# A change to a kernel

A Trainium2 kernel in raw Bass. Each change is traced through the code before it is run; then its result is given, and at the end why.

## The inputs

From the reference program:

~~~python
D_MODEL = 1024
BATCH = 1
SEQ = 512
DEPTH = 1
GLA_HEADS = 4
GLA_DK_HEAD = 64
GLA_DV_HEAD = 128
GLA_DK = GLA_HEADS * GLA_DK_HEAD
GLA_DV = GLA_HEADS * GLA_DV_HEAD
GLA_GATE_RANK = 16
GLA_GATE_TAU = 16.0
GLA_CHUNK = 64
SWA_Q_HEADS = 8
SWA_KV_HEADS = 2
SWA_HEAD_DIM = 64
SWA_WINDOW = 128
SWA_BLOCK = 128
SWA_Q_DIM = SWA_Q_HEADS * SWA_HEAD_DIM
SWA_KV_DIM = SWA_KV_HEADS * SWA_HEAD_DIM
POOL_GROUPS = 4
POOL_GROUP_DIM = 128
POOL_DIM = POOL_GROUPS * POOL_GROUP_DIM
POOL_WINDOWS = (2, 4, 8, 16)
N_BRANCHES = 3
D_FF = 2816
CONV_WIDTH = 3
RMS_EPS = 1e-6
SPLIT_SIZES = (GLA_DK, GLA_DK, GLA_DV, GLA_GATE_RANK, GLA_DV,
               SWA_Q_DIM, SWA_KV_DIM, SWA_KV_DIM,
               POOL_DIM,
               N_BRANCHES * D_MODEL)
N_IN = sum(SPLIT_SIZES)
SPLIT_POINTS = tuple(int(v) for v in np.cumsum(SPLIT_SIZES)[:-1])
DEPTH_2 = 2
CHUNK = 64
QBLOCK = 128
N_A = DEPTH_2 // 2
N_B = DEPTH_2 - N_A
FOX_HEADS = 16
FOX_HEAD_DIM = 64
MLA_HEADS = 16
CONV_W = 3
def setup_inputs(seed=0):
    out = dict(first_inputs(seed))
    for name, value in second_inputs(seed + 1).items():
        if name != "x":
            out[name + "_2"] = value
    return out
def setup_inputs(seed=0):
    import zlib
    import numpy as np
    out = dict(_drawn_inputs(seed))
    spreads = {}
    factors = {'gla_b_gate': 2.723,
     'swa_sinks': 6.131,
     'ffn_conv_b': 6.574,
     'fox_norm_2': 8.0,
     'kv_in_norm_2': 8.0,
     'kv_norm_2': 8.0,
     'mla_norm_2': 8.0,
     'q_norm_2': 8.0,
     'ffn_norm_2': 7.84,
     'ffn_conv_b_2': 8.0,
     'final_norm_2': 2.839}
    for name, (base, spread) in spreads.items():
        noise = np.random.default_rng([zlib.crc32(name.encode()), seed]).standard_normal(out[name].shape)
        drawn = base * np.exp(spread * noise) if base else spread * noise
        out[name] = __import__('jax').numpy.asarray(drawn.astype(out[name].dtype))
    for name, factor in factors.items():
        out[name] = (out[name] * factor).astype(out[name].dtype)
    return out
~~~

## The kernel

This version passes the check below. Parts that the changes do not touch are left out, as marked.

~~~python
from contextlib import ExitStack
import numpy as np
import concourse.bass as bass
from concourse import mybir
ALU = mybir.AluOpType
ACT = mybir.ActivationFunctionType
AX = mybir.AxisListType
F32 = mybir.dt.float32
F32R = mybir.dt.float32r
BF16 = mybir.dt.bfloat16
U8 = mybir.dt.uint8
P = 128
T = 512
# ... lines 14 to 51 left out
ROWS = ((1, 384, 128), (2, 0, 256), (1, 0, 384), (0, 0, 512))
BANK_START = (False, True, True, True)
BY_BANK = ((3,), (2, 0), (1,))
COLS = ((0, 0, 512), (1, 0, 384), (2, 0, 256), (1, 384, 128))
# ... lines 56 to 138 left out
for _chunk in linear_plan():
    for _group, _, _first, _blocks, _col in _chunk:
# ... lines 141 to 147 left out
PIECES = [-(-max(col + blocks * P for _, _, _, blocks, col in chunk) // PIECE) for chunk in CHUNK_PARTS]
# ... lines 149 to 151 left out
    bank, prior, last, turn = {}, {}, {}, 0
# ... lines 153 to 178 left out
def on_chip_model(nc, xT, weights, params, consts, masks16, masks8, gate_up, pool_w, rope, resets, outT):
    with ExitStack() as ctx:
        def sem(name):
            return ctx.enter_context(nc.semaphore(name))
# ... lines 183 to 236 left out
        QT = tmp("QT", [P, 2 * T])
# ... lines 238 to 276 left out
        FB = nc.alloc_sbuf_tensor_at("FB", [P, KD, T], F32, offset=hh_at)
# ... lines 278 to 285 left out
        KA = fox("KA", [P, 2, 2, 2, T], F32R)
        QFULL = fox("QFULL", [P, T])
        KFULL = fox("KFULL", [P, T])
        FP = fox("FP", [P, 2, 5 * 2 * P])
        FPT = fox("FPT", [P, 2, 5 * 2 * P])
        foh_at = fox.at
        FOH = fox("FOH", [P, KD, T], F32R)
        FOL = fox("FOL", [P, KD, T], F32R)
        CUM = fox("CUM", [P, T])
        VST = fox("VST", [P, 2, NT, P])
        FZ = nc.alloc_sbuf_tensor_at("FZ", [P, 2, T], F32, offset=foh_at)
        ONES = nc.alloc_sbuf_tensor_at("ONES", [P, T], F32, offset=foh_at + 2 * T * 4)
        CUMH = over("CUMH", [P, T], foh_at + 3 * T * 4, F32R)
        CUML = over("CUML", [P, T], foh_at + 4 * T * 4, F32R)
        mla = Region(arena)
        CQH = mla("CQH", [P, QLORA_K, T], F32R)
        CQL = mla("CQL", [P, QLORA_K, T], F32R)
        LH = mla("LH", [P, LORA_K, T], F32R)
        LL = mla("LL", [P, LORA_K, T], F32R)
        KRH = mla("KRH", [P, T], F32R)
        KRS = over("KRS", [P, T], mla.at - T * 4)
        KRF = over("KRF", [P, T], mla.at)
        KRL = mla("KRL", [P, T], F32R)
        CS = mla("CS", [P, 2, T])
        QNH = mla("QNH", [P, 2, T], F32R)
        QNF = over("QNF", [P, 2, T], mla.at)
        QNL = mla("QNL", [P, 2, T], F32R)
        KNH = mla("KNH", [P, 2, T], F32R)
        KNF = over("KNF", [P, 2, T], mla.at)
        KNL = mla("KNL", [P, 2, T], F32R)
        QRHL = mla("QRHL", [P, 2, T], F32R)
        MV = mla("MV", [P, NT, 2 * P])
        MP = mla("MP", [P, 2, 5 * 2 * P])
        mol_at = mla.at
        MOL = mla("MOL", [P, MLA_H, T], F32R)
        MPT = mla("MPT", [P, 5 * 2 * P])
        RSTDK = over("RSTDK", [P, T], poolw_at)
        MOH = nc.alloc_sbuf_tensor_at("MOH", [P, MLA_H, T], F32R, offset=hh_at)
        QRS = nc.alloc_sbuf_tensor_at("QRS", [P, T], F32, offset=sq_at)
        RT = nc.alloc_sbuf_tensor_at("RT", [P, T], F32, offset=sq_at + T * 4)
        TURNED = nc.alloc_sbuf_tensor_at("TURNED", [P, T], F32, offset=sumsq_at)
        CKV = nc.alloc_sbuf_tensor_at("CKV", [P, LORA_K, T], F32, offset=mol_at)
        CQ = nc.alloc_sbuf_tensor_at("CQ", [P, QLORA_K, T], F32, offset=mol_at + LORA_K * T * 4)
        HMH = over("HMH", [P, KD, T], mol_at + 8 * T * 4, F32R)
        HML = over("HML", [P, KD, T], mol_at - 8 * T * 4, F32R)
        HUH = over("HUH", [P, KD, T], arena, F32R)
        HUL = over("HUL", [P, KD, T], arena + KD * T * 4, F32R)
        ACTH2 = over("ACTH2", [P, KF, T], arena + 2 * KD * T * 4, F32R)
        ACTL2_PARTS = [over("ACTL20", [P, 2 * KD, T], hh_at, F32R),
                       over("ACTL21", [P, KF - 2 * KD, T], arena + (2 * KD + KF) * T * 4, F32R)]
        def as_tiles(*tensors):
            return [t[:, j, :] for t in tensors for j in range(t.shape[1])]
        H = (as_tiles(HH), as_tiles(HL))
        H_OF = {"mla": (as_tiles(HMH), as_tiles(HML)), "ffnpre2": (as_tiles(HUH), as_tiles(HUL))}
        ACTS = [(as_tiles(ACTH), as_tiles(ACTL))] * 2 + [(as_tiles(ACTH2), as_tiles(*ACTL2_PARTS))]
        assert max(r.at for r in (mix, tmp, ffn, fox, mla)) <= arena + ARENA
        ps = ctx.enter_context(nc.psum_tensor("ps", [P, 8, T], F32))
        EX = ps[:, 6:8, :].rearrange("p a t -> p (a t)")
        par_in, w_in, x_in = sem("par_in"), [sem(f"w_in{s}") for s in range(RING)], [sem(f"x_in{n}") for n in range(KD // 2)]
        const_in = sem("const_in")
        w_hi, w_lo = sem("w_hi"), sem("w_lo")
        lin_done, drained = sem("lin_done"), sem("drained")
        h_hi, h_lo, sq_done, sumsq, cleared = sem("h_hi"), sem("h_lo"), sem("sq_done"), sem("sumsq"), sem("cleared")
        stat_done, ln_done, rstd_done, x_done = sem("stat_done"), sem("ln_done"), sem("rstd_done"), sem("x_done")
        col_done, col_read = sem("col_done"), sem("col_read")
        g_l, g_z, g_act, g_dve = sem("g_l"), sem("g_z"), sem("g_act"), sem("g_dve")
        g_ex, g_dec, g_lev, g_s, g_sel = sem("g_ex"), sem("g_dec"), sem("g_lev"), sem("g_s"), sem("g_sel")
        g_kd, g_kt, g_kdt, g_ds, g_st, g_qe = (sem(n) for n in ("g_kd", "g_kt", "g_kdt", "g_ds", "g_st", "g_qe"))
        g_o, g_sq, g_ss, g_ln, g_rg, g_silu, g_r, g_hi = (
            sem(n) for n in ("g_o", "g_sq", "g_ss", "g_ln", "g_rg", "g_silu", "g_r", "g_hi"))
        s_s, s_m, s_e, s_p, s_t, s_turned, s_o, s_hi, s_y, s_dve = (
            sem(n) for n in ("s_s", "s_m", "s_e", "s_p", "s_t", "s_turned", "s_o", "s_hi", "s_y", "s_dve"))
        p_dve, p_d, p_o, p_hi, p_y = (sem(n) for n in ("p_dve", "p_d", "p_o", "p_hi", "p_y"))
        gated, mer_dve, merged, merged_tiles = (sem(n) for n in ("gated", "mer_dve", "merged", "merged_tiles"))
        tap, conv_done, act_done, ffn_dve, acts = (sem(n) for n in ("tap", "conv_done", "act_done", "ffn_dve", "acts"))
        post_dve = sem("post_dve")
        a_s, a_m, a_e, a_p, a_t, a_pt, a_o, a_hi, a_rs = (
            sem(n) for n in ("a_s", "a_m", "a_e", "a_p", "a_t", "a_pt", "a_o", "a_hi", "a_rs"))
        f_act, f_dve, f_qk, f_v, f_y = (sem(n) for n in ("f_act", "f_dve", "f_qk", "f_v", "f_y"))
        fq_hi, fk_hi, f_cum = (sem(n) for n in ("fq_hi", "fk_hi", "f_cum"))
# ... lines 366 to 372 stand in the diff
        SQ_AT, HH_AT, STAT_AT = {}, {}, {}
        n_sq = n_hh = 0
        for k, (site, squares, tiles) in enumerate(
                [("mixpre", 8, 8), ("mixpost", 8, 0), ("ffnpre0", 8, 8), ("ffnpost", 8, 0), ("fox", 8, 8),
                 ("ffnpre1", 8, 8), ("kvin", 8, 8), ("kvn", 2, 0), ("mla", 0, 8), ("qn", 6, 0), ("ffnpre2", 8, 8),
                 ("final", 8, 0)]):
            SQ_AT[site], HH_AT[site] = n_sq, n_hh
            n_sq, n_hh = n_sq + squares, n_hh + tiles
        for k, site in enumerate(["mixpre", "mixpost", "ffnpre0", "ffnpost", "fox", "ffnpre1", "kvin", "kvn", "qn",
                                  "ffnpre2", "final"]):
            STAT_AT[site] = k
        SITES = list(STAT_AT)
        def par(name, at=0, n=1):
            return PAR[:, bass.ds(PARAM[name] + at, n)]
        def con(name, n=1, at=0):
            return CON[:, CONST[name] + at:CONST[name] + at + n]
        ident, ones = con("ident", P), con("ones", P)
        def tile(t, j):
            return t[:, bass.ds(j, 1), :].rearrange("p a n -> p (a n)")
        TOKEN_HALVES = (slice(0, T // 2), slice(T // 2, T))
        LAST_BANK, HALF_SUM = (BANK[f"down2.{KD - 1}"], 5), (7, 6)
        def chunk_cols(c):
            return max(col + blocks * P for _, _, _, blocks, col in CHUNK_PARTS[c])
        class Steps:
            def __init__(self, eng, s, start=0):
                self.eng, self.s, self.n = eng, s, start
            def __call__(self, ins):
                self.n = self.n + 1
                ins.then_inc(self.s, 1)
                self.eng.wait_ge(self.s, self.n)
        block = ctx.enter_context(nc.Block())
        @block.sync
        def _(sp):
            def fetch(c):
                slot, cols = c % RING, chunk_cols(c)
                sp.dma_start(RAW[:, slot, 0:cols],
                             weights[c:c + 1, :, 0:cols].rearrange("a p n -> (a p) n")).then_inc(w_in[slot], 16)
            sp.dma_start(PAR[:, 0:PARAM["conv0"]], params[:, 0:PARAM["conv0"]]).then_inc(par_in, 16)
            for n in range(KD // 2):
                sp.dma_start(X[:, 2 * n:2 * n + 2, :], xT[:, 2 * n:2 * n + 2, :]).then_inc(x_in[n], 16)
                fetch(n)
            sp.dma_start(CON[:, :], consts).then_inc(const_in, 16)
            sp.dma_start(M16F[:, :], masks16).then_inc(const_in, 16)
            sp.dma_start(M8F[:, :], masks8).then_inc(const_in, 16)
            sp.dma_start(GUP[0:16, :], gate_up).then_inc(const_in, 16)
            sp.dma_start(RESET[:, :], resets).then_inc(const_in, 16)
            sp.dma_start(PAR[:, PARAM["conv0"]:NPARAM], params[:, PARAM["conv0"]:NPARAM]).then_inc(const_in, 16)
            sp.dma_start(POOLW[:, :, :], pool_w).then_inc(const_in, 16)
            for c in range(RING, CHUNKS):
                sp.wait_ge(lin_done, FREED[c - RING])
                fetch(c)
                if c == chunk_of("kr"):
                    sp.wait_ge(drained, DRAIN["down1.7"])
                    sp.dma_start(CS[:, :, :], rope).then_inc(cs_in, 16)
            for n, half in enumerate(TOKEN_HALVES):
                for j in range(0, KD, 2):
                    sp.wait_ge(out_ready, n * KD + j + 2)
                    sp.dma_start(outT[:, j:j + 2, half], X[:, j:j + 2, half]).then_inc(out_done, 16)
            sp.wait_ge(out_done, 16 * KD)
        @block.gpsimd
        def _(pool):
            for c in range(CHUNKS):
                slot, cols = c % RING, chunk_cols(c)
                pool.wait_ge(w_hi, c + 1)
                for first in range(0, cols, PIECE):
                    w = slice(first, min(first + PIECE, cols))
                    pool.tensor_tensor(WLO[:, slot, w], RAW[:, slot, w], WHI[:, slot, w].bitcast(F32), ALU.subtract
                                       ).then_inc(w_lo, 1)
        @block.tensor
        def _(pe):
            def split_mm(out, wh, wl, hh, hl, first, last):
                pe.matmul(out, wh, hh, start=first, stop=False)
                pe.matmul(out, wh, hl, start=False, stop=False)
                return pe.matmul(out, wl, hh, start=False, stop=last)
            seen = [0]
            def weights_ready(c, end):
                pieces = LO_AT[c] + -(-end // PIECE)
                if pieces > seen[0]:
                    pe.wait_ge(w_lo, pieces)
                    seen[0] = pieces
# ... lines 453 to 511 left out
            def gla_scores(level):
                if level:
                    pe.wait_ge(g_lev, level)
                for pair in range(2):
                    if level:
                        pe.wait_ge(g_sel, 4 * (level - 1) + 2 * pair + 2)
                    for n in range(pair * 2, pair * 2 + 2):
                        for a in range(2):
                            for v in range(2):
                                rows = slice(v * 64, v * 64 + 64)
                                if level:
                                    at = slice(a * T + n * P, a * T + (n + 1) * P)
                                    k_, q_ = KT[rows, at], QT[rows, at]
# ... lines 525 to 536 left out
                                          KT[:, a * T + n * P:a * T + (n + 1) * P], ident)
                mm.then_inc(g_kt, 1)
            def gla_states():
                pe.wait_ge(g_kdt, 2)
                for c in range(NCHUNK - 1):
                    rows, n = slice(c % 2 * 64, c % 2 * 64 + 64), c // 2
                    for h in range(GLA_H):
                        mm = pe.matmul(ps[h % 2 * 64:h % 2 * 64 + 64, 2 + 2 * (h // 2) + c % 2, c // 2 * P:(c // 2 + 1) * P],
                                       KDT[rows, n, h * 64:(h + 1) * 64], GV[rows, n, h * P:(h + 1) * P],
                                       start=True, stop=True)
                mm.then_inc(g_ds, 1)
            def gla_outputs():
                pe.wait_ge(g_st, 2 * (NCHUNK - 1))
                pe.wait_ge(g_qe, 1)
                for a in range(2):
                    for h in (2 * a, 2 * a + 1):
                        for n in range(NT):
                            pe.matmul(ps[:, 2 + h, n * P:(n + 1) * P], GV[:, n, h * P:(h + 1) * P],
                                      ATT[:, h % 2 * 2 + n // 2, n % 2 * 2 + a, :], start=n == 0, stop=False,
                                      skip_group_check=True)
                    for c in range(1, NCHUNK):
                        for h in (2 * a, 2 * a + 1):
                            rows = slice(h % 2 * 64, h % 2 * 64 + 64)
                            mm = pe.matmul(ps[:, 2 + h, c * 64:(c + 1) * 64], SALL[rows, a, c, :],
                                           QT[rows, a * T + c * 64:a * T + (c + 1) * 64], start=False,
                                           stop=c == NCHUNK - 1, skip_group_check=True)
                    mm.then_inc(g_o, 2)
            def gla_sum(h):
                pe.wait_ge(g_sq, h + 1)
                if h == 1:
                    pe.wait_ge(p_y, 4)
                if h >= 2:
                    pe.wait_ge(g_ln, h - 1)
                pe.matmul(ps[:, 6 + h % 2, :], ones, SQ[:, h % 2, :], start=True, stop=True).then_inc(g_ss, 1)
            def pool_mix(g):
                pe.wait_ge(p_d, g + 1)
                if g:
                    pe.wait_ge(p_y, g)
                pe.matmul(ps[:, 7, :], POOLW[:, g, :], DIFF[:, g % 2, :], start=True, stop=True).then_inc(p_o, 1)
            def swa_scores(n):
                pe.wait_ge(s_turned, 4 * n) if n else pe.wait_ge(g_hi, 4 * GLA_H)
                for h in range(SWA_H):
                    for b in range(2):
                        at = (h % 2 * 2 + b) * P
                        pe.matmul(ps[:, 2 + h // 2, at:at + P], M16[:, 0:P],
                                  M16[:, (2 if b else 1 if n else 3) * P:][:, 0:P],
                                  start=h % 2 + b == 0, stop=False, skip_group_check=True)
                for h in (0, 4, 1, 5, 2, 6, 3, 7):
                    v, g = h // SWA_G, h % SWA_G
                    rows = slice(v * 64, v * 64 + 64)
                    keys = 2 if n else 1
                    mm = pe.matmul(ps[:, 2 + h // 2, h % 2 * 256 + (2 - keys) * P:h % 2 * 256 + 256],
                                   FT[rows, F_SQ + g, n * P:(n + 1) * P],
                                   FT[rows, F_SK, (n + 1 - keys) * P:(n + 1) * P], start=False, stop=True,
                                   skip_group_check=True)
                mm.then_inc(s_s, 1)
            def swa_turn(n):
                pe.wait_ge(s_p, n + 1)
                for b in range(0 if n else 1, 2):
                    for v in range(2):
                        for g in range(4):
                            mm = pe.transpose(ps[:, 2 + 2 * b + v, g * P:(g + 1) * P],
                                              SP[:, SWA_G * v + g, b * P:(b + 1) * P], ident)
                mm.then_inc(s_t, 1)
            def swa_weigh(n):
                pe.wait_ge(s_turned, 4 * n + 4)
                pe.wait_ge(s_y, n) if n else pe.wait_ge(g_ln, GLA_H)
                for b in range(0 if n else 1, 2):
                    for v in range(2):
                        mm = pe.matmul(ps[v * 64:v * 64 + 64, 6, :], SV[:, n - 1 + b, v * 64:v * 64 + 64],
                                       SPT[:, 2 * b + v, :], start=b == 0 or n == 0, stop=b == 1)
                mm.then_inc(s_o, 1)
            def gate(b, j):
                group(f"g{b}.{j}", *H)
            def branch(b, j):
                if j == 0:
                    if b == POOL:
                        pe.wait_ge(p_y, 4)
                    elif b == SWA:
                        pe.wait_ge(s_y, NT)
# ... lines 617 to 622 stand in the diff
            pe.wait_ge(const_in, 7 * 16)
            stats("mixpre", 8)
            group("q0", *H)
            group("q1", *H)
            pe.wait_ge(drained, DRAIN["k1"])
            for a in range(2):
                mm = pe.matmul(ps[:, 2 + a, :], GUP[0:16, a * P:(a + 1) * P], FT[0:16, F_LOW, :], start=True, stop=True)
            mm.then_inc(g_l, 1)
            by_token_scale("mixpre")
            pe.wait_ge(g_z, 2)
            for at in range(NT):
                for r in range(NT):
                    token_part(f"v.{r}", at, 512, *H, KD, (r,))
            pe.wait_ge(drained, DRAIN["v.3"])
            gla_scores(0)
            group("pu0", *H)
            gla_scores(1)
            group("pu1", *H)
            gla_scores(2)
            group("pu2", *H)
            gla_scores(3)
            group("pu3", *H)
            gla_scores(4)
            token_part("sv", 0, P, *H, KD, range(NT))
            gla_scores(5)
            group("sq0", *H)
            gla_scores(6)
            group("sq1", *H)
            gla_turn_keys()
            group("sq2", *H)
            gla_states()
            group("sq3", *H)
            group("r0", *H)
            pool_mix(0)
            group("r1", *H)
            pool_mix(1)
            group("r2", *H)
            pool_mix(2)
            group("r3", *H)
            gla_outputs()
            pool_mix(3)
            gate(POOL, 0)
            gla_sum(0)
            gla_sum(1)
            gate(POOL, 1)
            gla_sum(2)
            gla_sum(3)
            branch(POOL, 0)
            branch(POOL, 1)
            gate(POOL, 2)
            gate(POOL, 3)
            branch(POOL, 2)
            swa_scores(0)
            gate(POOL, 4)
            gate(POOL, 5)
            swa_turn(0)
            branch(POOL, 3)
            swa_weigh(0)
            swa_scores(1)
            branch(POOL, 4)
            gate(POOL, 6)
            branch(POOL, 5)
            swa_turn(1)
            branch(POOL, 6)
            swa_weigh(1)
            swa_scores(2)
            gate(POOL, 7)
            gate(SWA, 0)
            swa_turn(2)
            branch(POOL, 7)
            swa_weigh(2)
            swa_scores(3)
            gate(SWA, 1)
            gate(SWA, 2)
            swa_turn(3)
            gate(SWA, 3)
            swa_weigh(3)
            gate(SWA, 4)
            for j in range(KD):
                if j >= 3:
# ... lines 703 to 742 left out
            def turn(n, B, probs):
                pe.wait_ge(a_p, n + 1)
                for bank, tiles in ((0, (0,)), (1, (1, 3)), (2, (2,))):
                    for j in tiles:
                        _, col, _ = COLS[j]
                        for i in range(j, NT):
                            rb, rc, _ = ROWS[i]
# ... lines 750 to 768 left out
            def fox_scores(p, h):
                B, r = 2 + 3 * h, p % 2
                for i in (3, 2, 0, 1):
                    bank, col, _ = ROWS[i]
# ... lines 773 to 835 left out
            def mla_scores(n):
# ... lines 837 to 839 left out
                for i in (3, 2, 0, 1):
                    bank, col, _ = ROWS[i]
# ... lines 842 to 907 left out
            for n, half in enumerate(TOKEN_HALVES):
                for c, first, blocks, _ in PARTS[last]:
# ... lines 910 to 921 left out
        def _(act):
# ... lines 923 to 929 left out
            def apart():
                act.sem_inc(waited, 1)
# ... lines 932 to 948 left out
            def fb_square(stage, j, site):
                if j < KD - 1:
                    product(f"{stage}.{j}")
                    square(j, j % 2, tile(FB, j), site)
# ... lines 953 to 960 left out
            act.activation(RSTD[:, 0:1], SUMSQ[:, 0:1], ACT.Square).then_inc(warm, 1)
            act.wait_ge(warm, 1)
# ... lines 963 to 1144 left out
            act.activation(WARM[:, :], con("one"), ACT.Exp).then_inc(warm, 1)
            act.wait_ge(warm, 2)
# ... lines 1147 to 1232 left out
                mla_exp(b)
                casts(chunk_of(f"qr.{p + 1}") + RING)
                mla_turned(a)
                casts(chunk_of(f"qn.{a + 2}") + RING)
                rotated_hi(p + 1)
                query_hi(a + 2)
                key_hi(a + 2)
                key_hi(b + 2)
                casts(chunk_of(f"kn.{b + 2}") + RING)
                mla_out(a)
                mla_turned(b)
                query_hi(b + 2)
                casts(chunk_of(f"qn.{b + 2}") + RING)
                mla_out(b)
            def last_pair(p):
                a, b = 2 * p, 2 * p + 1
                mla_exp(a)
                mla_exp(b)
                casts(chunk_of(f"mv{p}.0") + RING)
                mla_turned(a)
                casts(chunk_of("mlao.0", 0) + RING)
                mla_out(a)
                casts(chunk_of("mlao.1", 0) + RING)
                mla_turned(b)
                mla_out(b)
            key_hi(0)
            key_hi(1)
            casts(chunk_of("qn.1"))
            rotated_hi(0)
            query_hi(0)
            casts(chunk_of("qn.1") + 1)
            query_hi(1)
            casts(chunk_of("qn.1") + 3)
            for p in range(MLA_H // 2 - 1):
                mla_pair(p)
            last_pair(MLA_H // 2 - 1)
            for j in range(KD):
                casts(chunk_of(f"mlao.{j}") + 3)
                product(f"mlao.{j}")
                h_tile(j, j % 2, "ffnpre2", "ffnpre2")
            root("ffnpre2", D, RSTD)
            ffn(2, lambda j: square(j, j % 2, tile(X, j), "final"))
            act.wait_ge(sumsq, SQ_AT["final"] + KD - 1)
            for n, half in enumerate(TOKEN_HALVES):
                act.wait_ge(half_x, n + 1)
                act.activation(SQ[:, 1, half], X[:, KD - 1, half], ACT.Square).then_inc(half_sq, 1)
                act.wait_ge(half_sum, n + 1)
                act.activation(RSTD[:, half], ps[:, HALF_SUM[n], half], ACT.Ln, bias=con("eps"), scale=1.0 / D).then_inc(half_ln, 1)
                act.wait_ge(half_ln, n + 1)
                act.activation(RSTD[:, half], RSTD[:, half], ACT.Exp, scale=-0.5).then_inc(half_rstd, 1)
                if n == 0:
                    act.activation(WARM[:, :], con("one"), ACT.Ln).then_inc(last_table, 1)
            act.wait_ge(last_table, 1)
        @block.vector
        def _(dve):
            dve.sem_inc(sumsq, 2)
            dve.sem_inc(acts, 1)
            dve.sem_inc(f_y, 1)
            dve.sem_inc(m_y, 2)
            clears = [0]
            def mul(out, a, b):
                return dve.tensor_tensor(out, a, b, ALU.mult)
            def stt(out, a, scalar, b, op0, op1):
                return dve.scalar_tensor_tensor(out, a, scalar, b, op0, op1)
            def clear_sum(site):
                if STAT_AT[site]:
                    dve.wait_ge(stat_done, STAT_AT[site])
                dve.memset(SUMSQ[:, :], 0.0).then_inc(cleared, 1)
                dve.wait_ge(cleared, STAT_AT[site] + 1)
            def add_square(j, slot, site):
                dve.wait_ge(sq_done, j + (SQ_AT[site] + 1))
                dve.wait_ge(sumsq, j + (SQ_AT[site] + 2))
                dve.tensor_tensor(SUMSQ[:, :], SUMSQ[:, :], SQ[:, slot, :], ALU.add).then_inc(sumsq, 1)
            def lo_tile(j, gain, site):
                dve.wait_ge(h_hi, j + (HH_AT[site] + 1))
                hi, lo = H_OF.get(site, H)
                stt(lo[j], tile(X, j), par(gain, j), hi[j].bitcast(F32), ALU.mult, ALU.subtract).then_inc(h_lo, 1)
            def scale_known(site):
                dve.wait_ge(rstd_done, STAT_AT[site] + 1)
            def each_tile(body, n=KD):
# ... lines 1313 to 1318 stand in the diff
                dve.wait_ge(x_in[n], 16)
                for j in (2 * n, 2 * n + 1):
                    lo_tile(j, "mixpre", "mixpre")
                for j in (2 * n, 2 * n + 1):
                    add_square(j, j % 2, "mixpre")
            dve.wait_ge(const_in, 16 * 7)
            dve.tensor_copy(M8[:, :], M8F[:, :])
            dve.tensor_copy(M16[:, :], M16F[:, :])
            scale_known("mixpre")
            def drain(name, out, factor=None):
                dve.wait_ge(lin_done, DONE[name])
                if factor is None:
                    mul(out, ps[:, BANK[name], :], RSTD[:, :]).then_inc(drained, 1)
                else:
                    stt(out, ps[:, BANK[name], :], factor, RSTD[:, :], ALU.mult, ALU.mult).then_inc(drained, 1)
            def drain_rows(name, out, r, rcol):
                dve.wait_ge(lin_done, DONE[name])
                dve.tensor_scalar(out, ps[:, BANK[name], :], rcol[:, r:r + 1], None, ALU.mult).then_inc(drained, 1)
            def col_scale(count):
                dve.wait_ge(col_done, count)
                dve.tensor_copy(RCOL[:, :], ps[:, 7, 0:NT]).then_inc(col_read, 1)
                dve.wait_ge(col_read, count)
            def drain_by_token(name, out, rows, width, rcol):
                n = rows[1] - rows[0]
                dve.wait_ge(lin_done, DONE[name])
                mul(out, ps[:, BANK[name], :].rearrange("p (n w) -> p n w", n=n),
                    rcol[:, rows[0]:rows[1]].unsqueeze(2).broadcast_to([P, n, width])).then_inc(drained, 1)
            def exponents(size):
                b = BC[:, :].rearrange("p (n h s) -> p n h s", h=2, s=size)
                x = EX.rearrange("p (n h s) -> p n h s", h=2, s=size)
                nb = T // size
                mid = b[:, :, 0, size - 1:size].broadcast_to([P, nb, size])
                dve.tensor_tensor(x[:, :, 1, :], b[:, :, 1, :], mid, ALU.subtract)
                return dve.tensor_tensor(x[:, :, 0, :], mid, b[:, :, 0, :], ALU.subtract)
            def select(level):
                for n, b in enumerate((0, 2, 1, 3)):
                    dve.wait_ge(g_s, 2 * level + n // 2 + 1)
                    m = M8[:, level * P:(level + 1) * P].unsqueeze(1).broadcast_to([P, 4, P])
                    dve.copy_predicated(ATT[:, b, :, :], m, ps[:, 2 + b, :].rearrange("p (x i) -> p x i", x=4)
                                        ).then_inc(g_sel, 1)
            def operands(level):
                dve.wait_ge(g_dec, level)
                if level > 1:
                    dve.wait_ge(g_s, 2 * level)
                mul(QT[:, :], EX, FT[:, F_Q:F_Q + 2, :].rearrange("p a t -> p (a t)"))
                mul(KT[:, :], EX, FT[:, F_K:F_K + 2, :].rearrange("p a t -> p (a t)")).then_inc(g_lev, 1)
            def begin_level(level):
                if level > 1:
                    dve.wait_ge(g_lev, level - 1)
                exponents(LEVELS[level - 1]).then_inc(g_ex, 1)
            drain("low", FT[:, F_LOW, :])
            drain("sk", FT[:, F_SK, :])
            drain("k0", FT[:, F_K, :])
            drain("k1", FT[:, F_K + 1, :])
            drain("q0", FT[:, F_Q, :], 0.125)
            drain("q1", FT[:, F_Q + 1, :], 0.125)
            dve.wait_ge(g_l, 1)
            for a in range(2):
                dve.tensor_scalar(GZ[:, a * T:(a + 1) * T], ps[:, 2 + a, :], par("bgate", a), None, ALU.add
                                  ).then_inc(g_z, 1)
            dve.wait_ge(g_act, 3)
            stt(GZ[:, :], GZ[:, :], 0.0, GL[:, :], ALU.min, ALU.subtract).then_inc(g_dve, 1)
            dve.memset(ATT[:, :, :, :], 0.0)
            dve.wait_ge(g_dve, 1)
            dve.tensor_scalar(GL[:, :], GZ[:, :], 1.0 / 16, None, ALU.mult).then_inc(g_dve, 1)
            dve.wait_ge(g_dve, 2)
            dve.tensor_tensor_scan(BC[:, :], RESET[:, :], GL[:, :], 0.0, ALU.mult, ALU.add).then_inc(g_dve, 1)
            col_scale(1)
            for r in range(NT):
                drain_rows(f"v.{r}", GV[:, r, :], r, RCOL)
            dve.wait_ge(g_dve, 3)
            begin_level(1)
            select(0)
            operands(1)
            begin_level(2)
            drain("pu0", FT[:, F_PU, :])
            select(1)
            operands(2)
            begin_level(3)
            drain("pu1", FT[:, F_PU + 1, :])
# ... lines 1399 to 1424 left out
            mul(QT[:, :], EX, FT[:, F_Q:F_Q + 2, :].rearrange("p a t -> p (a t)")).then_inc(g_qe, 1)
# ... lines 1426 to 1593 left out
            def post_norm(site, nxt, done):
                scale_known(site)
                dve.sem_inc(sumsq, 1)
                def scaled(j):
                    stt(tile(FB, j), tile(FB, j), par(site, j), RSTD[:, :], ALU.mult, ALU.mult).then_inc(post_dve, 1)
                def added(j):
                    dve.wait_ge(post_dve, j + (done + 1))
                    dve.tensor_tensor(tile(X, j), tile(X, j), tile(FB, j), ALU.add).then_inc(x_done, 1)
# ... lines 1602 to 1621 left out
            def into_fb(stage, site):
                clear_sum(site)
                for j in range(KD):
# ... lines 1625 to 1628 left out
                    dve.tensor_scalar(tile(FB, j), ps[:, BANK[name], :], 1.0, None, ALU.mult).then_inc(drained, 1)
# ... lines 1630 to 1863 left out
def weight_chunks(i):
# ... lines 1865 to 1923 left out
    for c, parts in enumerate(CHUNK_PARTS):
        for _, matrix, first, blocks, col in parts:
# ... lines 1926 to 2001 left out
~~~

## The check

Each version is built for the chip and then run in the instruction-level simulator with its race detector on. The run must end, and the outputs must be finite and agree with the reference within bounds. A version can fail by a data race, a semaphore race, a deadlock, NaN or inf, wrong values, a read of memory that it has not written, or a refusal by the build. The simulator fills memory that was never written with NaN and refuses most reads of bytes that still belong to an earlier tile.

## Change 1, to the kernel above

~~~diff
--- before.py
+++ after.py
@@ -366,7 +366,7 @@
         m_rot, m_dve, lat_hi, lat_done, m_y, cs_in = (
             sem(n) for n in ("m_rot", "m_dve", "lat_hi", "lat_done", "m_y", "cs_in"))
         q_hi, k_hi, kr_hi, rope_hi, head_ready = (sem(n) for n in ("q_hi", "k_hi", "kr_hi", "rope_hi", "head_ready"))
-        waited, warm = sem("waited"), sem("warm")
+        waited, warm, zeroed = sem("waited"), sem("warm"), sem("zeroed")
         out_done, out_ready = sem("out_done"), sem("out_ready")
         half_done, half_x, half_sq, half_sum, half_ln, half_rstd, last_table = (
             sem(n) for n in ("half_done", "half_x", "half_sq", "half_sum", "half_ln", "half_rstd", "last_table"))
@@ -617,6 +617,9 @@
                     else:
                         pe.wait_ge(g_hi, 4 * GLA_H)
                 group(f"y{b}.{j}", *branches[b])
+            pe.wait_ge(zeroed, 1)
+            for _ in range(4):
+                pe.matmul(ps[:, 7, :], QT[:, 0:P], QT[:, 0:T], start=True, stop=True)
             for at in range(KD // 2):
                 for name in IN_HEAD:
                     part(name, at, *H, by_tile("mixpre"))
@@ -1313,6 +1316,7 @@
                 for i in range(0, n // 2):
                     for k in range(2):
                         body(i * 2 + k, k)
+            dve.memset(QT[:, 0:T], 0.0).then_inc(zeroed, 1)
             clear_sum("mixpre")
             dve.wait_ge(par_in, 16)
             for n in range(KD // 2):
~~~

### Trace

1. Hunks in order.
 - Semaphores: `waited, warm` gains `zeroed`, one new semaphore.
 - Tensor queue: before the `IN_HEAD` loop, a wait `zeroed >= 1`, then four matmuls into `ps[:, 7, :]` (bank 7), stationary `QT[:, 0:P]`, moving `QT[:, 0:T]`, each `start=True, stop=True`.
 - Vector queue: `dve.memset(QT[:, 0:T], 0.0).then_inc(zeroed, 1)` ahead of `clear_sum("mixpre")`.

2. Can the wait be met? On the vector queue, what comes before the memset is the `sem_inc` calls on `sumsq`, `acts`, `f_y` and `m_y`, plus function definitions. None of these waits. The memset stands after `each_tile`, at the indentation of `clear_sum`, so it runs once. `zeroed` goes 0 to 1 and the tensor queue needs 1. The memset depends on nothing from PE, so no cycle can form. One increment and one wait also leave no second increment that could meet the wait. The increment sits on the memset itself, so it fires at completion.

3. Are all bytes read written first? `QT = tmp("QT", [P, 2 * T])` is 128 by 1024. The memset covers columns 0 to 511 on all partitions. The matmuls read 0 to 127 and 0 to 511, both inside. Columns 512 to 1023 stay unwritten and are not read here. The product is 0 everywhere, so no NaN arises.

4. Are the operands legal? Contraction is 128 partitions, M = 128, N = 512. The output is 128 by 512 fp32 = 2048 bytes per partition, exactly one bank. Both operands are the same tensor, hence the same dtype. `QT` is declared without a dtype, as are tensors such as `CS` and `QFULL`, against explicit `F32R` elsewhere; `gla_scores` already uses `QT` as a matmul operand. The stationary and moving reads overlap, but both are reads. Memset on the vector engine into SBUF is an ordinary write.

5. Does the write to bank 7 meet another user? Matmuls complete in program order, as the Trainium skill's TensorE page states. Later PE writes to bank 7 therefore land after these four. Printed readers of bank 7 on the vector engine start with `col_scale(1)`: `dve.wait_ge(col_done, count)`, then the read of `ps[:, 7, 0:NT]`. `col_done` would come from `by_token_scale("mixpre")`, later on the same PE queue. Drains wait `lin_done` from later groups. ScalarE's printed first instruction touches `RSTD` and `SUMSQ`, not PSUM. Its statistics read must follow `stats("mixpre", 8)`; the body is left out, but the sum it needs is produced by PE later.

6. Do the `has_written` bits matter? The four matmuls leave all bits of bank 7 set and the values zero. A later group without a starting flag would accumulate onto 0, the same as overwriting by 0 plus the term. A later `start=True` clears the bits. Neither case changes a value. Each added group is closed by `stop=True`, so no open group is left for a checker.

7. Could the first real writer of `QT` overtake the PE reads? That writer is `operands(1)`: `mul(QT[:, :], EX, ...)`. Before it the vector queue has passed `dve.wait_ge(lin_done, DONE["low"])`, `g_l >= 1`, and in `select(0)` `g_s >= 1` and `2`. All are raised by PE instructions after the added matmuls, whose in-order completion closes the write-after-read. The same chain covers the memset, which comes earlier on the vector queue and was observed by PE through `zeroed`.

8. Does another tensor share `QT`'s bytes early? `GZ`, `GL`, `BC` and `ATT` are written only after `lin_done` or `g_l`, behind the PE reads. `FB` is at `hh_at`, and the regions `ffn`, `fox` and `mla` come into use later. The unguarded early transfers are `M16F`, `M8F`, `GUP`, `RESET`, `POOLW`, `PAR`, `CON`. If a staging mask lay over `QT`, its DMA would be unordered with the memset and the PE reads. Their declarations are left out, so nothing printed shows such an overlap. `FT` and `GV` must live beside `QT` in GLA, and `HH`, `HL` beside it as well, since linear groups interleave with `gla_scores`, and `X` too, since `post_norm` adds to it later.

9. Neighbours and count. `clear_sum("mixpre")` writes `SUMSQ`, disjoint from `QT` as a live accumulator; the memset merely delays it. On PE the following `part` calls have their own waits on weights and activations, and no count in `lin_done` changes, since the new matmuls increment nothing. The printed semaphores add up to somewhat over a hundred, below the 256 on the core, of which some are reserved.

10. Weighing: no printed line gives a fault. The riskiest access is the early memset and read of `QT[:, 0:T]`. Its reuse by `operands(1)` is closed by `dve.wait_ge(g_s, 2 * level + n // 2 + 1)`. What remains is a hidden overlay of a mask staging buffer. Forecast: the version passes, with warm-up matmuls on zeros that alter no result.

Verdict before the run: it passes the check (chance of passing: 85 in 100).

### Result

The version passed the check.

## Why change 1 passed

A near version failed with a data race:

~~~text
RaceCondition: Single-core race (core 0)
WRITE(HH_49) without proper synchronization with prior op READ(FB_120) which is PE instruction #2, but this WRITE is only synchronized with PE instructions through #0.
Prior Instruction I-2054 :  PE Matmult out=[dt.float32@ps_set+3584:[[4096, 128], [1, 512]]] in=[dt.float32@FB_120_set:[[4096, 128], [1, 512]], dt.float32@FB_120_set:[[4096, 128], [1, 128]]] start_tensor_calc=True stop_tensor_calc=True tile_size=(128, 128) tile_position=(0, 0) 
[cut]
~~~

From that version to this one:

~~~diff
--- before.py
+++ after.py
@@ -620,5 +620,5 @@
             pe.wait_ge(zeroed, 1)
             for _ in range(4):
-                pe.matmul(ps[:, 7, :], FB[:, 0, 0:P], FB[:, 0, :], start=True, stop=True)
+                pe.matmul(ps[:, 7, :], QT[:, 0:P], QT[:, 0:T], start=True, stop=True)
             for at in range(KD // 2):
                 for name in IN_HEAD:
@@ -1317,5 +1317,5 @@
                     for k in range(2):
                         body(i * 2 + k, k)
-            dve.memset(FB[:, 0, :], 0.0).then_inc(zeroed, 1)
+            dve.memset(QT[:, 0:T], 0.0).then_inc(zeroed, 1)
             clear_sum("mixpre")
             dve.wait_ge(par_in, 16)
~~~

The added matmuls need a zeroed operand at the very start. The risk is whose bytes it borrows. `dve.memset(QT[:, 0:T], 0.0).then_inc(zeroed, 1)` and `pe.wait_ge(zeroed, 1)` order write before read. The read must also finish before the bytes get another writer. The first printed later writer of `QT`, in `operands(1)`, comes after the vector queue's waits on `lin_done`, `g_l` and, in `select(0)`, `g_s`. The matmuls that raise these come later on PE's queue, and the Trainium skill's TensorE page says matmuls complete in program order.

The near version used `FB[:, 0, :]` in both places. `FB` is allocated with `offset=hh_at`, the address that `MOH` also uses and, by its name, that of `HH`. The message reports WRITE(HH_49) against the PE read of FB_120, PE instruction #2, while the write is synchronised with PE only through #0. The `h_hi` tiles of "mixpre" are written during the input phase, when nothing makes the writer wait for the dummy matmuls; the writer is likely ScalarE, its `HH` write being left out. Moving the operand to `QT` takes it off those bytes. The deciding rule, from the message: a write must be synchronised with every earlier read of the same bytes by another engine, under whatever tensor name.

On a chip. No chip run of this version is shown, and a pass in the simulator leaves that open.

The trace in hindsight. The forecast was right. Step 7 decided it: it followed the next writer of `QT` and the PE-raised semaphores in front of it. Step 8 asked the right question about shared bytes, but rested partly on left-out declarations ("Their declarations are left out") and inferred that `X`, `HH` and `HL` lie beside `QT`. The pass settles for the simulator that no early transfer or tile write races with `QT`. Step 5 relied on left-out ScalarE and `by_token_scale` lines. Step 4 left the dtype of `QT` partly to existing use; the build accepted it. Step 8's list of unguarded early transfers is incomplete: the printed sync queue also issues the `X` loads and the first `fetch(n)` writes into `RAW` with no wait. The step took up `X` later but never `RAW`. The other steps hold as far as the printed lines show.

To carry over. When dummy matmuls borrow an existing buffer at kernel start, look up every tensor that shares those bytes and check that its first writer waits on something that shows the borrowed read complete, such as an increment on a later PE matmul.
